# A change to a kernel

A Trainium2 kernel in raw Bass. Each change is traced through the code before it is run; then its result is given, and at the end why.

## The inputs

From the reference program:

~~~python
D_MODEL = 1024
BATCH = 1
SEQ = 1024
DEPTH = 1
HEAD_DIM = 64
N_Q_HEADS = 8
N_KV_HEADS = 2
ATTN_WIDTH = N_Q_HEADS * HEAD_DIM
KV_WIDTH = N_KV_HEADS * HEAD_DIM
CONV_WIDTH = D_MODEL - ATTN_WIDTH
MIX_WIDTH = ATTN_WIDTH + CONV_WIDTH
CONV_KERNEL = 31
WINDOW = 128
BLOCK = 128
ROPE_THETA = 10000.0
EPS = 1e-6
IN_WIDTH = ATTN_WIDTH + 2 * KV_WIDTH + ATTN_WIDTH + 2 * CONV_WIDTH + CONV_WIDTH
kernel_name = "hybrid_swa_sink_conformer_adaln"
_drawn_inputs = setup_inputs
def setup_inputs(seed: int = 0) -> dict:
    key = jax.random.key(seed)
    ks = jax.random.split(key, 16)
    f32 = jnp.float32
    n = lambda k, shape, s: jax.random.normal(k, shape, f32) * s
    return {
        "x": n(ks[0], (BATCH, SEQ, D_MODEL), 1.0),
        "c": n(ks[1], (BATCH, D_MODEL), 1.0),
        "w_ada": n(ks[2], (DEPTH, D_MODEL, 3 * D_MODEL), 0.5 * D_MODEL ** -0.5),
        "b_ada": n(ks[3], (DEPTH, 3 * D_MODEL), 0.02),
        "norm_w": 1.0 + n(ks[4], (DEPTH, D_MODEL), 0.02),
        "w_in": n(ks[5], (DEPTH, D_MODEL, IN_WIDTH), D_MODEL ** -0.5),
        "q_norm_w": 1.0 + n(ks[6], (DEPTH, HEAD_DIM), 0.02),
        "k_norm_w": 1.0 + n(ks[7], (DEPTH, HEAD_DIM), 0.02),
        "sinks": n(ks[8], (DEPTH, N_Q_HEADS), 0.5),
        "conv_w": n(ks[9], (DEPTH, CONV_KERNEL, CONV_WIDTH), CONV_KERNEL ** -0.5),
        "conv_b": n(ks[10], (DEPTH, CONV_WIDTH), 0.02),
        "ln_w": 1.0 + n(ks[11], (DEPTH, CONV_WIDTH), 0.02),
        "ln_b": n(ks[12], (DEPTH, CONV_WIDTH), 0.02),
        "w_out": n(ks[13], (DEPTH, MIX_WIDTH, D_MODEL), MIX_WIDTH ** -0.5),
    }
def setup_inputs(seed=0):
    import zlib
    import numpy as np
    out = dict(_drawn_inputs(seed))
    spreads = {}
    factors = {'b_ada': 7.04,
     'norm_w': 8.0,
     'q_norm_w': 8.0,
     'k_norm_w': 8.0,
     'sinks': 64.0,
     'conv_b': 26.486,
     'ln_w': 39.335,
     'ln_b': 40.595}
    for name, (base, spread) in spreads.items():
        noise = np.random.default_rng([zlib.crc32(name.encode()), seed]).standard_normal(out[name].shape)
        drawn = base * np.exp(spread * noise) if base else spread * noise
        out[name] = __import__('jax').numpy.asarray(drawn.astype(out[name].dtype))
    for name, factor in factors.items():
        out[name] = (out[name] * factor).astype(out[name].dtype)
    return out
~~~

## The kernel

This version passes the check below. Parts that the changes do not touch are left out, as marked.

~~~python
from contextlib import ExitStack
import numpy as np
import concourse.bass as bass
from concourse import mybir
F32 = mybir.dt.float32
F32R = mybir.dt.float32r
U8 = mybir.dt.uint8
ALU = mybir.AluOpType
ACT = mybir.ActivationFunctionType
AX = mybir.AxisListType
P = 128
D = 1024
S = 1024
HALF = 512
KT = D // P
NT = S // P
DH = 64
NH = 8
NKV = 2
GRP = NH // NKV
TAPS = 31
PAD = TAPS - 1
# ... lines 23 to 28 left out
def build(nc, x, c, w_ada, b_ada, norm_w, w_in, q_norm_w, k_norm_w, sinks,
          conv_w, conv_b, ln_w, ln_b, w_out, rope_rows, out):
    base = 16512
    def at(name, shape, dtype, offset):
        return nc.alloc_sbuf_tensor_at(name, [P] + shape, dtype, offset=base + offset)
    H_AT, W_AT, RAW_AT, XG_AT, C_AT, S_AT = 0, 65536, 131072, 143360, 176128, 201216
    Z_AT = W_AT
# ... lines 36 to 43 stand in the diff
    vrows = at("vrows", [P], F32, Z_AT)
    cwrows = at("cwrows", [512], F32, Z_AT + 512)
    h32 = at("h32", [2, HALF], F32, Z_AT + 2560)
    junk = at("junk", [D], F32, Z_AT + 6656)
    ada_acc = at("ada_acc", [2, 2, 2 * P], F32, Z_AT + 10752)
    gdiag = at("gdiag", [NT, P], F32, Z_AT + 8192)
    raw = at("raw", [3, 1024], F32, RAW_AT)
    xs = at("xs", [NT, D], F32, XG_AT)
    att = at("att", [NCT, S], F32, XG_AT)
    gb = at("gb", [NCT, S], F32, XG_AT + 16384)
    gacc = at("gacc", [D], F32, XG_AT + 16384)
    sel1 = at("sel1", [NH, P], F32, XG_AT + 16384 + 12288)
    xr = at("xr", [NT, D], F32, XG_AT)
    z = at("z", [NCT, ZW], F32, C_AT)
    cacc = at("cacc", [2, S], F32, C_AT + 4 * 4 * ZW)
    slab = at("slab", [3, KT, 2, P], F32, C_AT)
    lnbuf = at("lnbuf", [2, ZW], F32, C_AT + 2 * 4 * ZW)
    v = at("v", [5, P], F32, S_AT)
    qT = at("qT", [GRP, P], F32, S_AT + 2560)
    kT = at("kT", [2, P], F32, S_AT + 4608)
    ropr = at("ropr", [P], F32, S_AT + 5632)
    tab = at("tab", [2, 2, NKV, DH], F32, S_AT + 6144)
    gbc = at("gbc", [D], F32, S_AT)
    obuf = at("obuf", [2, HALF], F32, S_AT + 4096)
    spot = [S_AT + 8192]
    def small(name, shape, dtype=F32):
        t = at(name, shape, dtype, spot[0])
# ... lines 71 to 79 left out
    snk = small("snk", [NH])
    nsnk = small("nsnk", [NH])
# ... lines 82 to 87 left out
    rsq = small("rsq", [10])
# ... lines 89 to 92 left out
    nmx = small("nmx", [2, NH])
    sdiff = small("sdiff", [NH])
    esink = small("esink", [NH])
    psum_p = small("psum_p", [NH])
    rden = small("rden", [NH])
# ... lines 98 to 100 left out
    with ExitStack() as ctx:
        def psum(name, shape):
            return ctx.enter_context(nc.psum_tensor(name, [P] + shape, F32))
        def sem(name):
            return ctx.enter_context(nc.semaphore(name))
        pm = psum("pm", [3, HALF])
        ps = psum("ps", [2, HALF])
        tr = psum("tr", [2, HALF])
        pv = psum("pv", [HALF])
        s_vec, s_cw, s_bc = sem("s_vec"), sem("s_cw"), sem("s_bc")
        s_x = [sem(f"s_x{t}") for t in range(NT)]
        s_slab = [sem(f"s_slab{i}") for i in range(3)]
        s_raw = [sem(f"s_raw{i}") for i in range(3)]
        s_rope = sem("s_rope")
# ... lines 115 to 122 stand in the diff
        p_mean, p_var, p_bc, p_out = sem("p_mean"), sem("p_var"), sem("p_bc"), sem("p_out")
        a_cols, a_ssx, a_h32, a_hi, a_tanh = sem("a_cols"), sem("a_ssx"), sem("a_h32"), sem("a_hi"), sem("a_tanh")
        a_v, a_pt, a_exp, a_qT, a_sel = sem("a_v"), sem("a_pt"), sem("a_exp"), sem("a_qT"), sem("a_sel")
        a_pn, a_att, a_yhi, a_gbc, a_sq, a_ty = sem("a_pn"), sem("a_att"), sem("a_yhi"), sem("a_gbc"), sem("a_sq"), sem("a_ty")
        a_link = sem("a_link")
        d_cact, d_xn, d_ada, d_ab, d_hhi, d_hlo = sem("d_cact"), sem("d_xn"), sem("d_ada"), sem("d_ab"), sem("d_hhi"), sem("d_hlo")
        d_glu, d_conv, d_gp, d_gcol, d_ss, d_qn = sem("d_glu"), sem("d_conv"), sem("d_gp"), sem("d_gcol"), sem("d_ss"), sem("d_qn")
        d_cp, d_nmx, d_rden, d_gate, d_ya = sem("d_cp"), sem("d_nmx"), sem("d_rden"), sem("d_gate"), sem("d_ya")
        d_gdiag, d_s23, d_dm, d_var, d_ldiag, d_e, d_v, d_yb, d_o, d_link = (
            sem("d_gdiag"), sem("d_s23"), sem("d_dm"), sem("d_var"), sem("d_ldiag"), sem("d_e"), sem("d_v"),
            sem("d_yb"), sem("d_o"), sem("d_link"))
# ... lines 134 to 140 left out
        pieces = [(0, 0), (1, 0), (0, 1), (1, 1)] + [(u, p) for u in range(2, len(units)) for p in range(2)]
        raws = [("w", i) for i in range(10)] + [("g", i) for i in range(KT)] + [("w", i) for i in range(10, len(pieces))]
        raw_at = {key: r for r, key in enumerate(raws)}
        def transfers(u, p):
            src, c0 = units[u]
            if src is w_in:
                return 4 if GA0 <= c0 < A0 else 1
            return 2 if p == 0 else 1
        raw_due = []
        total = [0, 0, 0]
# ... lines 151 to 158 stand in the diff
        block = ctx.enter_context(nc.Block())
        @block.sync
        def _(sp):
            k0 = 0
            for vec, n in ((c, 8), (norm_w, 8), (b_ada, 24), (conv_b, 4), (ln_w, 4), (ln_b, 4)):
# ... lines 164 to 167 left out
            def load_raw(r):
                kind, i = raws[r]
                if r >= 3:
                    was, n = raws[r - 3]
                    sp.wait_ge(g_lo if was == "w" else d_gp, n + 1)
# ... lines 173 to 176 left out
                u, p = pieces[i]
                src, c0 = units[u]
                if src is w_out and p == 0:
                    for g in range(NKV):
                        sp.dma_start(raw[g * DH:(g + 1) * DH, r % 3, :].rearrange("p (k n) -> p k n", k=4),
                                     src[0, g * 256:(g + 1) * 256, c0:c0 + U].rearrange("(k p) n -> p k n", p=DH)
                                     ).then_inc(s_raw[r % 3], 16)
                    return
                if transfers(u, p) == 4:
                    for j in range(2):
                        for g in range(NKV):
                            first = GA0 + (4 * g + 2 * ((c0 - GA0) // U) + j) * DH
                            sp.dma_start(dst.rearrange("p (k j g d) -> p k j g d", k=4, j=2, g=NKV)[:, :, j, g, :],
# ... lines 190 to 205 left out
            sp.dma_start(cwrows[0:TAPS, :], conv_w[0]).then_inc(s_cw, 16)
# ... lines 207 to 210 left out
            sp.dma_start(wqk[:, 0, :], q_norm_w.to_broadcast([P, DH])).then_inc(s_bc, 16)
            sp.dma_start(wqk[:, 1, :], k_norm_w.to_broadcast([P, DH])).then_inc(s_bc, 16)
            sp.dma_start(snk[:, :], sinks.to_broadcast([P, NH])).then_inc(s_bc, 16)
# ... lines 214 to 231 left out
            while r < len(raws):
                load_raw(r)
                r += 1
                if raws[r - 1] == ("w", 27):
                    for t in range(4):
                        sp.wait_ge(g_ylo, 4)
                        sp.dma_start(xr[:, t, :], x[0, t * P:(t + 1) * P, :]).then_inc(s_xr[t], 16)
            for t in range(4, NT):
                sp.wait_ge(g_ylo, t + 1)
                sp.dma_start(xr[:, t, :], x[0, t * P:(t + 1) * P, :]).then_inc(s_xr[t], 16)
            for i in range(2 * NT):
                sp.wait_ge(g_fin, i + 1)
# ... lines 244 to 248 left out
        def _(gp):
            linked = [0]
            def link(ins):
                linked[0] += 1
                ins.then_inc(g_link, 1)
                gp.wait_ge(g_link, linked[0])
# ... lines 255 to 267 left out
            def w_lo(i):
                gp.wait_ge(a_hi, i + 1)
                slot, ks = whalf(i)
                gp.tensor_tensor(wts[:, slot, 1, ks, :],
                                 raw[:, raw_at["w", i] % 3, :].rearrange("p (k n) -> p k n", k=4),
                                 wts[:, slot, 0, ks, :].bitcast(F32), ALU.subtract).then_inc(g_lo, 1)
# ... lines 274 to 282 left out
            def tables(t):
                gp.wait_ge(s_rope, 16 * (t + 1))
                if t >= 2:
                    gp.wait_ge(g_rope, t - 1)
                cc = ropr[:, 0:DH].unsqueeze(1).to_broadcast([P, NKV, DH])
                gp.tensor_tensor(tab[:, t % 2, 0, :, :], cc, wqk[:, :, :], ALU.mult)
                for lo, other in ((0, 32), (32, 0)):
                    ss = ropr[:, DH + lo:DH + lo + 32].unsqueeze(1).to_broadcast([P, NKV, 32])
                    last = gp.tensor_tensor(tab[:, t % 2, 1, :, lo:lo + 32], ss, wqk[:, :, other:other + 32], ALU.mult)
                last.then_inc(g_tab, 1)
            def rms_qk(t):
                gp.wait_ge(d_ss, t + 1)
                if t:
                    gp.wait_ge(d_qn, t)
                link(gp.tensor_scalar(tiny[:, 0:10], ssq[:, :], 1.0 / DH, EPS, ALU.mult, ALU.add))
                gp.tensor_tensor(rsq[:, :], tiny[:, 0:10], mhalf[:, :], ALU.pow).then_inc(g_rs, 1)
            def rope(t):
                gp.wait_ge(d_qn, t + 1)
# ... lines 301 to 304 left out
                for i, part, grp, n in ((0, q, NKV, GRP), (1, k, 1, NKV)):
                    src = qk[:, part].rearrange("p (g j d) -> p g j d", g=grp, d=DH)
                    r1 = rot1[:, part].rearrange("p (j g d) -> p g j d", g=grp, d=DH)
                    r2 = rot2[:, part].rearrange("p (j g d) -> p g j d", g=grp, d=DH)
                    co = tab[:, t % 2, 0, i, :].unsqueeze(1).unsqueeze(1).to_broadcast([P, grp, n, DH])
                    gp.tensor_tensor(r1, src, co, ALU.mult)
                    for lo, other in ((0, 32), (32, 0)):
                        si = tab[:, t % 2, 1, i, lo:lo + 32].unsqueeze(1).unsqueeze(1).to_broadcast([P, grp, n, 32])
                        last = gp.tensor_tensor(r2[:, :, :, lo:lo + 32], src[:, :, :, other:other + 32], si, ALU.mult)
                link(last)
                gp.tensor_tensor(rot1[:, :], rot1[:, :], rot2[:, :], ALU.add).then_inc(g_rope, 1)
# ... lines 316 to 351 stand in the diff
                    gp.affine_select(out=sel0[:, :, :], in_=sel0[:, :, :], compare_op=ALU.is_ge, fill=FILL,
# ... lines 353 to 367 stand in the diff
                gp.wait_ge(a_yhi, k + 1)
                gp.tensor_tensor(h[:, 1, k, :], src, h[:, 0, k, :].bitcast(F32), ALU.subtract).then_inc(g_ylo, 1)
            gp.wait_ge(d_conv, 4 * TAPS)
            gp.tensor_tensor(lnbuf[:, 0, 0:S], cacc[:, 0, :], cacc[:, 1, :], ALU.add).then_inc(g_s01, 1)
            for j in range(NCT):
                y_lo(j, att[:, j, :])
            for i in range(26, 30):
                w_lo(i)
            gp.wait_ge(d_var, 1)
            link(gp.tensor_scalar(tiny[:, 0:8], ssx[:, :], 1.0 / 512, EPS, ALU.mult, ALU.add))
# ... lines 378 to 380 left out
            for i in range(2 * NT):
# ... lines 382 to 385 left out
                gp.tensor_tensor(xr[:, t, sl], xr[:, t, sl], obuf[:, i % 2, :], ALU.add).then_inc(g_fin, 1)
        @block.tensor
        def _(pe):
# ... lines 389 to 435 left out
            for k in range(KT):
# ... lines 437 to 440 left out
                if k % 4 == 0:
                    pe.wait_ge(g_lo, 2 if k == 0 else 4)
# ... lines 443 to 461 left out
            def bank(i):
                return pm[:, (i - 6) % 3, :]
            def wait_bank(i):
# ... lines 465 to 470 left out
                    pe.wait_ge(d_glu, 4)
                elif j < 16:
                    pair, part = (j - 8) // 4, (j - 8) % 4
                    if part < 2:
                        pe.wait_ge(a_tanh, 4 + 2 * pair + part + 1)
# ... lines 476 to 482 stand in the diff
            for pair in range(2):
                for slot in (2, 0):
                    if pair == 0:
                        pe.wait_ge(g_lo, split_done(2 if slot == 2 else 3))
                    for half in range(2):
                        wait_bank(use)
                        for k in range(KT):
                            last = channel_step(bank(use), slot, pair * P, half, k)
# ... lines 491 to 494 left out
            for i in range(KT):
                last = pe.matmul(tr[:, 0, i:i + 1], gacc[:, i * P:(i + 1) * P], ones[:, 0:1], start=True, stop=True)
            last.then_inc(p_gcol, 1)
            def transpose_qk(b):
                pe.wait_ge(g_rope, b + 1)
# ... lines 500 to 503 left out
                if b >= 2:
                    pe.wait_ge(a_pt, 2 * (b - 1))
                for j in range(GRP):
                    pe.transpose(tr[:, 0, j * P:(j + 1) * P], rot1[:, j * P:(j + 1) * P], ident[:, :])
                pe.transpose(tr[:, 1, 0:P], rot1[:, 512:640], ident[:, :]).then_inc(p_T, 1)
            def scores(b, jj):
                pe.wait_ge(a_qT, b + 1)
                if b == 0 and jj == 0:
                    pe.wait_ge(d_glu, 2)
                    pe.wait_ge(a_tanh, 3)
                if 2 * b + jj:
                    pe.wait_ge(a_sel, 2 * b + jj)
                if 2 * (b - 1) + jj > 0:
                    pe.wait_ge(d_cp, 2 * (b - 1) + jj)
                for jh in range(2):
                    for g in range(NKV):
                        lhs = qT[g * DH:(g + 1) * DH, 2 * jj + jh, :]
                        if b:
                            o, rhs = ps[:, g, jh * 256:(jh + 1) * 256], kT[g * DH:(g + 1) * DH, :, :]
                        else:
                            o, rhs = ps[:, g, jh * 256:jh * 256 + P], kT[g * DH:(g + 1) * DH, 0, :]
                        last = pe.matmul(o, lhs, rhs, start=True, stop=True)
                last.then_inc(p_S, 1)
            def transpose_p(b):
                pe.wait_ge(a_pn, b + 1)
                pe.wait_ge(a_qT, min(b + 2, NT))
                if b:
                    pe.wait_ge(a_pt, 2 * b)
                s = sel1 if b % 2 else sel0
                for g in range(NKV):
                    for j in range(GRP):
                        last = pe.transpose(tr[:, g, j * P:(j + 1) * P], s[:, (j // 2) * 4 + g * 2 + j % 2, :], ident[:, :])
                    last.then_inc(p_PT, 1)
            def times_v(b, g):
                pe.wait_ge(g_mask, 2 * b + g + 1)
                pe.wait_ge(a_v, b + 1)
                if b:
                    pe.wait_ge(a_att, b)
# ... lines 542 to 575 stand in the diff
                        if part == 0:
                            o = bank(i).rearrange("p (s n) -> p s n", s=2)
                            w_hi, w_lo = wts[:, 2:4, 0, k, :], wts[:, 2:4, 1, k, :]
                        else:
                            o = bank(i)[:, 0:256]
                            w_hi, w_lo = wts[:, 1, 0, k, :], wts[:, 1, 1, k, :]
                        x_hi, x_lo = h[:, 0, k, ts], h[:, 1, k, ts]
                        pe.matmul(o, x_hi, w_hi, start=(k == 0), stop=False)
                        pe.matmul(o, x_hi, w_lo, start=False, stop=False)
                        last = pe.matmul(o, x_lo, w_hi, start=False, stop=(k == KT - 1))
                    last.then_inc(p_main, 1)
            def gate_row():
                pe.wait_ge(d_gdiag, 1)
                pe.wait_ge(a_pt, 2 * NT)
                for half in range(2):
                    last = pe.matmul(tr[:, half, :], ones[:, :], gdiag[:, 4 * half:4 * half + 4, :], start=True, stop=True)
                last.then_inc(p_gbc, 1)
            for m in range(2 * NCT):
                n = NT + m
                for half in range(2):
                    i = 32 + 2 * m + half
                    for k in range(KT):
                        attention_step(n, half * KT + k)
                        if m == 5 and half == 0 and k == 0:
# ... lines 600 to 607 stand in the diff
            pe.wait_ge(d_s23, 1)
            pe.wait_ge(d_cp, 14)
            for half in range(2):
                sl = slice(half * HALF, (half + 1) * HALF)
                for i in range(2):
                    last = pe.matmul(ps[:, half, :], ones[:, :], lnbuf[:, i, sl], start=(i == 0), stop=(i == 1))
            last.then_inc(p_mean, 1)
            obanks = [tr[:, 0, :], tr[:, 1, :], pm[:, 0, :], pm[:, 1, :], pm[:, 2, :]]
            def out_step(i, k):
# ... lines 617 to 619 left out
                w = [wts[:, 0:4:3, part, k, :] if n == 0 else wts[:, 1:3, part, k, :] for part in range(2)]
# ... lines 621 to 623 left out
            pe.wait_ge(g_lo, split_done(12))
            for i in range(5):
# ... lines 626 to 629 left out
                for k in range(NCT):
                    if i == 0:
                        pe.wait_ge(g_ylo, k + 1)
# ... lines 633 to 648 left out
            for i in range(2 * NT):
                if i >= 5:
                    pe.wait_ge(d_o, i - 4)
                if i == NT:
                    pe.wait_ge(g_lo, split_done(14))
                for k in range(NCT if i < 5 else 0, KT):
                    if i == 0:
                        pe.wait_ge(g_ylo, k + 1)
# ... lines 657 to 659 left out
        def _(act):
            linked = [0]
            def link(ins):
                linked[0] += 1
                ins.then_inc(a_link, 1)
                act.wait_ge(a_link, linked[0])
            act.wait_ge(p_rows, 1)
            act.activation(cols[:, :], pv[:, 0:52], ACT.Copy).then_inc(a_cols, 1)
# ... lines 668 to 674 left out
            def w_hi(i):
                u, _ = pieces[i]
                r = raw_at["w", i]
                act.wait_ge(s_raw[r % 3], raw_due[r])
                if free[u]:
                    act.wait_ge(p_main, free[u])
                slot, ks = whalf(i)
                act.activation(wts[:, slot, 0, ks, :], raw[:, r % 3, :].rearrange("p (k n) -> p k n", k=4),
                               ACT.Copy).then_inc(a_hi, 1)
# ... lines 684 to 716 left out
            w_hi(4)
            w_hi(5)
            tanh_g(0, 1, ps[:, 1, :], 4)
            tanh_g(1, 1, pm[:, 0, :], 6)
            for i in range(6, 10):
                w_hi(i)
# ... lines 723 to 725 left out
            for i in range(10, 14):
                w_hi(i)
            def bank(i):
                return pm[:, (i - 6) % 3, :]
            def squares_v(t):
                act.wait_ge(p_main, 16 + 2 * t + 2)
                if t:
                    act.wait_ge(g_rope, t)
                    act.wait_ge(d_ss, t)
                if t >= 5:
# ... lines 736 to 757 stand in the diff
                    act.wait_ge(p_S, 2 * b)
                act.activation(qT[:, :, :], tr[:, 0, :].rearrange("p (j n) -> p j n", j=GRP), ACT.Copy)
                act.activation(kT[:, b % 2, :], tr[:, 1, 0:P], ACT.Copy).then_inc(a_qT, 1)
            def copy_scores(b, jj):
                s = sel1 if b % 2 else sel0
                act.wait_ge(p_S, 2 * b + jj + 1)
                if b >= 2 and jj == 0:
                    act.wait_ge(p_PT, 2 * (b - 2) + 2)
                src = ps[:, :, :].rearrange("p g (j s n) -> p (g j) s n", j=2, s=2)[:, :, b % 2, :]
                act.activation(s[:, 4 * jj:4 * jj + 4, :], src, ACT.Copy).then_inc(a_sel, 1)
            def normalize(b):
                s = sel1 if b % 2 else sel0
                act.wait_ge(d_rden, b + 1)
                for i in range(NH):
                    last = act.activation(s[:, i, :], s[:, i, :], ACT.Copy, scale=rden[:, i:i + 1])
                last.then_inc(a_pn, 1)
            def copy_att(b):
                act.wait_ge(p_PV, 2 * b + 2)
                act.activation(att[:, :, b * P:(b + 1) * P], pv[:, :].rearrange("p (j n) -> p j n", j=GRP),
                               ACT.Copy).then_inc(a_att, 1)
            def tanh_gate(m, half):
                i = 32 + 2 * m + half
                act.wait_ge(p_main, i + 1)
# ... lines 781 to 786 stand in the diff
                else:
                    if m > NCT:
                        act.wait_ge(d_ya, 2 * (m - NCT - 1) + half + 1)
                    dst = obuf[:, half, :]
# ... lines 791 to 825 stand in the diff
                if n == 13:
                    act.wait_ge(p_gbc, 1)
                    act.wait_ge(p_PV, 16)
# ... lines 829 to 835 stand in the diff
            act.wait_ge(p_main, 48)
            for j in range(NCT):
                act.wait_ge(d_ya, 2 * j + 2)
                y_hi(j, att[:, j, :])
            conv_out = [cacc[:, 0, :], cacc[:, 1, :], z[:, 0, 0:S], z[:, 1, 0:S]]
# ... lines 841 to 847 left out
            for i in range(26, 30):
                w_hi(i)
# ... lines 850 to 858 left out
        def _(dve):
            linked = [0]
            def link(ins):
                linked[0] += 1
                ins.then_inc(d_link, 1)
                dve.wait_ge(d_link, linked[0])
            dve.wait_ge(a_cols, 2)
            link(dve.scalar_tensor_tensor(out=cact[:, :], in0=cact[:, :], scalar=1.0, in1=cols[:, C_C:C_C + KT],
                                          op0=ALU.add, op1=ALU.mult))
            dve.tensor_scalar(cact[:, :], cact[:, :], 0.5, None, ALU.mult).then_inc(d_cact, 1)
# ... lines 869 to 872 left out
            def normalize_x(t):
                dve.tensor_scalar(xs[:, t, :], xs[:, t, :], rsx[:, t:t + 1], None, ALU.mult).then_inc(d_xn, 1)
            def ada_sums(k):
# ... lines 876 to 880 left out
                for i in range(3):
                    for ch in range(2):
# ... lines 883 to 887 left out
                        else:
                            dve.wait_ge(d_ada, 6 * k + 2 * i + ch - 1)
                            ins = dve.scalar_tensor_tensor(out=acc, in0=src, scalar=cact[:, ct:ct + 1], in1=acc,
                                                           op0=ALU.mult, op1=ALU.add)
                        ins.then_inc(d_ada, 1)
            def ada_finish(k):
                dve.wait_ge(p_ada, k + 1)
                b = pv if k % 2 == 0 else ps[:, 1, :]
                dve.scalar_tensor_tensor(out=modA[:, k:k + 1], in0=b[:, 1:2], scalar=bs1[:, k:k + 1],
                                         in1=cols[:, C_NW + k:C_NW + k + 1], op0=ALU.add, op1=ALU.mult).then_inc(d_ab, 1)
                dve.tensor_tensor(modB[:, k:k + 1], b[:, 0:1], cols[:, C_SH + k:C_SH + k + 1], ALU.add).then_inc(d_ab, 1)
# ... lines 899 to 925 left out
            def glu(i, half, src, use, n_tanh):
# ... lines 927 to 929 left out
                dve.scalar_tensor_tensor(out=z[:, i, sl], in0=z[:, i, sl], scalar=1.0, in1=src,
                                         op0=ALU.add, op1=ALU.mult).then_inc(d_glu, 1)
            done = [0]
            def conv(n):
                for s in range(done[0], done[0] + n):
                    g, j = s // TAPS, s % TAPS
                    if j == 0:
                        dve.wait_ge(d_link, linked[0])
                        dve.wait_ge(d_glu, 4 * g + 4)
                        if g == 1:
                            dve.wait_ge(d_conv, 2 * TAPS)
                    for e in range(2):
                        i = 2 * g + e
                        acc = cacc[:, e, :] if g == 0 else z[:, e, 0:S]
                        src = z[:, i, j:j + S]
                        if j == 0:
                            ins = dve.tensor_scalar(acc, src, cw[:, i, 0:1], cols[:, C_CB + i:C_CB + i + 1],
                                                    ALU.mult, ALU.add)
                        else:
                            dve.wait_ge(d_conv, 2 * s + e - 1)
                            ins = dve.scalar_tensor_tensor(out=acc, in0=src, scalar=cw[:, i, j:j + 1], in1=acc,
                                                           op0=ALU.mult, op1=ALU.add)
                        ins.then_inc(d_conv, 1)
                done[0] += n
# ... lines 954 to 958 left out
            def gate_sum(i):
                r = raw_at["g", i]
                dve.wait_ge(s_raw[r % 3], raw_due[r])
                if i == 0:
                    dve.wait_ge(p_xT, 16)
                    ins = dve.tensor_scalar(gacc[:, :], raw[:, r % 3, :], cact[:, i:i + 1], None, ALU.mult)
                else:
                    dve.wait_ge(d_gp, i)
                    ins = dve.scalar_tensor_tensor(out=gacc[:, :], in0=raw[:, r % 3, :], scalar=cact[:, i:i + 1],
                                                   in1=gacc[:, :], op0=ALU.mult, op1=ALU.add)
                ins.then_inc(d_gp, 1)
            conv(2)
            for i in range(4):
                gate_sum(i)
                conv(1)
            glu(2, 0, pm[:, (10 - 6) % 3, :], 10, 5)
            conv(1)
            gate_sum(4)
            glu(2, 1, pm[:, (11 - 6) % 3, :], 11, 6)
            for i in range(5, 8):
                conv(1)
                gate_sum(i)
            conv(2)
            glu(3, 0, pm[:, (14 - 6) % 3, :], 14, 7)
            conv(2)
            glu(3, 1, pm[:, (15 - 6) % 3, :], 15, 8)
            dve.wait_ge(p_gcol, 1)
            dve.tensor_tensor(gcol[:, :], tr[:, 0, 0:KT], cols[:, C_GT:C_GT + KT], ALU.add).then_inc(d_gcol, 1)
            def bank(i):
                return pm[:, (i - 6) % 3, :]
            def sum_squares(t):
                dve.wait_ge(a_v, t + 1)
                if t:
                    dve.wait_ge(g_rs, t)
# ... lines 993 to 1006 stand in the diff
                src = ps[:, :, :].rearrange("p g (j s n) -> p (g j) s n", j=2, s=2)[:, :, 1 - b % 2, :]
                dve.copy_predicated(s[:, 4 * jj:4 * jj + 4, :], later[:, :].unsqueeze(1).to_broadcast([P, 4, P]),
                                    src).then_inc(d_cp, 1)
            def row_max(b):
                s = sel1 if b % 2 else sel0
                if b == 0:
# ... lines 1013 to 1028 stand in the diff
                sl = slice(half * HALF, (half + 1) * HALF)
                dve.wait_ge(a_tanh, 8 + 2 * m + half + 1)
                dst = gb[:, m, sl] if m < NCT else obuf[:, half, :]
                dve.scalar_tensor_tensor(out=dst, in0=dst, scalar=1.0, in1=bank(i), op0=ALU.add,
                                         op1=ALU.mult).then_inc(d_gate, 1)
                if m >= NCT:
                    j = m - NCT
                    dve.wait_ge(d_gate, 2 * m + half + 1)
                    dve.wait_ge(a_att, NT)
                    dve.tensor_tensor(att[:, j, sl], att[:, j, sl], obuf[:, half, :], ALU.mult).then_inc(d_ya, 1)
            plan = [3, 3, 1, 1, 1, 1, 1, 1, 1, 1, 1, 1, 3, 3, 0, 0]
# ... lines 1040 to 1064 stand in the diff
                    dve.wait_ge(g_rope, NT)
                    dve.wait_ge(p_T, NT)
# ... lines 1067 to 1073 stand in the diff
            dve.tensor_tensor(lnbuf[:, 1, 0:S], conv_out[2], conv_out[3], ALU.add).then_inc(d_s23, 1)
            dve.wait_ge(p_mean, 1)
            for ct in range(NCT):
                dve.scalar_tensor_tensor(out=conv_out[ct], in0=ps[:, :, :].rearrange("p a n -> p (a n)"),
                                         scalar=-1.0 / 512, in1=conv_out[ct], op0=ALU.mult, op1=ALU.add).then_inc(d_dm, 1)
# ... lines 1079 to 1081 left out
            dve.tensor_tensor(lnbuf[:, 0, 0:S].rearrange("p (t n) -> p t n", t=NT),
                              ident[:, :].unsqueeze(1).to_broadcast([P, NT, P]),
                              rsx[:, :].unsqueeze(2).to_broadcast([P, NT, P]), ALU.mult).then_inc(d_ldiag, 1)
            dve.wait_ge(p_bc, 1)
            for ct in range(NCT):
                e = conv_out[ct]
                dve.wait_ge(a_sq, ct + 1)
                dve.tensor_tensor(e, e, ps[:, :, :].rearrange("p a n -> p (a n)"), ALU.mult).then_inc(d_e, 1)
                dve.wait_ge(a_ty, ct + 1)
                link(dve.tensor_scalar(e, e, lnc[:, 2, ct:ct + 1], lnc[:, 3, ct:ct + 1], ALU.mult, ALU.add))
                link(dve.scalar_tensor_tensor(out=lnbuf[:, 1, 0:S], in0=lnbuf[:, 1, 0:S], scalar=1.0, in1=e,
                                              op0=ALU.add, op1=ALU.mult))
                dve.tensor_tensor(gb[:, ct, :], gb[:, ct, :], lnbuf[:, 1, 0:S], ALU.mult).then_inc(d_yb, 1)
            obanks = [tr[:, 0, :], tr[:, 1, :], pm[:, 0, :], pm[:, 1, :], pm[:, 2, :]]
            for i in range(2 * NT):
                n = i // NT
                dve.wait_ge(p_out, i + 1)
                if i >= 2:
                    dve.wait_ge(g_fin, i - 1)
                dve.tensor_tensor(obuf[:, i % 2, :], obanks[i % 5], gbc[:, n * HALF:(n + 1) * HALF],
                                  ALU.mult).then_inc(d_o, 1)
# ... lines 1103 to 1119 left out
~~~

## The check

Each version is built for the chip and then run in the instruction-level simulator with its race detector on. The run must end, and the outputs must be finite and agree with the reference within bounds. A version can fail by a data race, a semaphore race, a deadlock, NaN or inf, wrong values, a read of memory that it has not written, or a refusal by the build. The simulator fills memory that was never written with NaN and refuses most reads of bytes that still belong to an earlier tile.

## Change 1, to the kernel above

~~~diff
--- before.py
+++ after.py
@@ -36,8 +36,8 @@
     h = at("h", [2, KT, S], F32R, H_AT)
     wts = at("wts", [4, 2, KT, U], F32R, W_AT)
     sel0 = at("sel0", [NH, P], F32, Z_AT)
-    pcur = at("pcur", [GRP, P], F32, Z_AT + 4096)
-    pprev = at("pprev", [GRP, P], F32, Z_AT + 6144)
+    pcur = [at("pcur0", [GRP, P], F32, Z_AT + 4096), at("pcur1", [GRP, P], F32, XG_AT + 24576)]
+    pprev = [at("pprev0", [GRP, P], F32, Z_AT + 6144), at("pprev1", [GRP, P], F32, XG_AT + 26624)]
     qk = at("qk", [10 * DH], F32, Z_AT + 8192)
     rot1 = at("rot1", [10 * DH], F32, Z_AT + 10752)
     rot2 = at("rot2", [10 * DH], F32, Z_AT + 13312)
@@ -115,8 +115,8 @@
         s_xr = [sem(f"s_xr{t}") for t in range(NT)]
         s_out = sem("s_out")
         g_const, g_rsx, g_lo, g_tab = sem("g_const"), sem("g_rsx"), sem("g_lo"), sem("g_tab")
-        g_sd, g_rs, g_mask, g_rope = sem("g_sd"), sem("g_rs"), sem("g_mask"), sem("g_rope")
-        g_den, g_blk0, g_ylo, g_fin, g_link = sem("g_den"), sem("g_blk0"), sem("g_ylo"), sem("g_fin"), sem("g_link")
+        g_rs, g_mask, g_rope = sem("g_rs"), sem("g_mask"), sem("g_rope")
+        g_blk0, g_ylo, g_fin, g_link = sem("g_blk0"), sem("g_ylo"), sem("g_fin"), sem("g_link")
         g_s01, g_rstd = sem("g_s01"), sem("g_rstd")
         p_rows, p_xT, p_ada, p_main = sem("p_rows"), sem("p_xT"), sem("p_ada"), sem("p_main")
         p_gcol, p_gbc, p_T, p_S, p_PT, p_PV = sem("p_gcol"), sem("p_gbc"), sem("p_T"), sem("p_S"), sem("p_PT"), sem("p_PV")
@@ -151,8 +151,8 @@
         for r, (kind, i) in enumerate(raws):
             total[r % 3] += 16 * (transfers(*pieces[i]) if kind == "w" else 1)
             raw_due.append(total[r % 3])
-        def split_done(u):
-            return max(i for i, (w, _) in enumerate(pieces) if w == u) + 1
+        def split_done(u, p=1):
+            return pieces.index((u, p)) + 1
         def whalf(i):
             u, p = pieces[i]
             return slots[u], slice(4 * p, 4 * p + 4)
@@ -316,36 +316,22 @@
             def masks(b, g):
                 gp.wait_ge(a_pt, 2 * b + g + 1)
                 if b:
-                    gp.affine_select(out=pprev[:, :, :], in_=pcur[:, :, :], compare_op=ALU.is_gt, fill=0.0,
+                    gp.affine_select(out=pprev[g][:, :, :], in_=pcur[g][:, :, :], compare_op=ALU.is_gt, fill=0.0,
                                      base=0, pattern=[[0, GRP], [-1, P]], channel_multiplier=1).then_inc(g_link, 1)
                     linked[0] += 1
                     gp.wait_ge(g_link, linked[0])
-                gp.affine_select(out=pcur[:, :, :], in_=pcur[:, :, :], compare_op=ALU.is_ge, fill=0.0,
+                gp.affine_select(out=pcur[g][:, :, :], in_=pcur[g][:, :, :], compare_op=ALU.is_ge, fill=0.0,
                                  base=0, pattern=[[0, GRP], [1, P]], channel_multiplier=-1).then_inc(g_mask, 1)
-            def sink_diff(b):
-                gp.wait_ge(d_nmx, b + 1)
-                if b:
-                    gp.wait_ge(a_exp, b)
-                gp.tensor_tensor(sdiff[:, :], nmx[:, b % 2, :], snk[:, :], ALU.add).then_inc(g_sd, 1)
-            def denominator(b):
-                gp.wait_ge(a_exp, b + 1)
-                gp.tensor_tensor(psum_p[:, :], psum_p[:, :], esink[:, :], ALU.add).then_inc(g_den, 1)
             tables(0)
             for i in range(10, 14):
                 w_lo(i)
             for n in range(12):
-                b2, b3, b4, t = n - 2, n - 3, n - 4, n - 1
-                if 0 <= b3 < NT:
-                    sink_diff(b3)
+                b2, b4, t = n - 2, n - 4, n - 1
+                if 0 <= b4 < NT:
+                    masks(b4, 0)
+                    masks(b4, 1)
                 if 0 <= t < NT:
                     rms_qk(t)
-                if 0 <= b4 < NT:
-                    masks(b4, 0)
-                if 0 <= b4 < NT:
-                    masks(b4, 1)
-                if 0 <= b3 < NT:
-                    denominator(b3)
-                if 0 <= t < NT:
                     rope(t)
                 if b2 == 0:
                     gp.wait_ge(a_sel, 2)
@@ -353,15 +339,9 @@
                                      base=0, pattern=[[0, NH], [-1, P]], channel_multiplier=1).then_inc(g_blk0, 1)
                 if n + 1 < NT:
                     tables(n + 1)
-                if n == 7:
-                    for i in range(14, 18):
-                        w_lo(i)
-                if n == 8:
-                    w_lo(18)
-                    w_lo(19)
-                if n == 10:
-                    w_lo(20)
-                    w_lo(21)
+                if 7 <= n < 11:
+                    w_lo(2 * n)
+                    w_lo(2 * n + 1)
             for i in range(22, 26):
                 w_lo(i)
             def y_lo(k, src):
@@ -476,7 +456,7 @@
                     else:
                         pe.wait_ge(d_glu, 4 + 2 * pair + part - 1)
                 elif j < 32:
-                    pe.wait_ge(d_qn, (j - 16) // 2 + 1)
+                    pe.wait_ge(a_v, (j - 16) // 2 + 1)
                 else:
                     pe.wait_ge(d_gate, j - 31)
             use = 8
@@ -542,34 +522,34 @@
                 else:
                     pe.wait_ge(d_glu, 3)
                 o = pv[g * DH:(g + 1) * DH, :]
-                last = pe.matmul(o, v[:, b % 5, g * DH:(g + 1) * DH], pcur[:, :, :], start=True, stop=(b == 0))
+                last = pe.matmul(o, v[:, b % 5, g * DH:(g + 1) * DH], pcur[g][:, :, :], start=True, stop=(b == 0))
                 if b:
-                    last = pe.matmul(o, v[:, (b - 1) % 5, g * DH:(g + 1) * DH], pprev[:, :, :], start=False, stop=True)
+                    last = pe.matmul(o, v[:, (b - 1) % 5, g * DH:(g + 1) * DH], pprev[g][:, :, :], start=False, stop=True)
                 last.then_inc(p_PV, 1)
             def attention_step(n, s):
                 new, old = n - 2, n - 4
                 if 0 <= old < NT:
                     if s == 0:
                         transpose_p(old)
+                    if s == 4:
+                        times_v(old, 0)
                     if s == 6:
-                        times_v(old, 0)
-                    if s == 15:
                         times_v(old, 1)
                 if 0 <= new < NT:
-                    if s == 9:
+                    if s == 5:
                         transpose_qk(new)
+                    if s == 8:
+                        scores(new, 0)
                     if s == 12:
-                        scores(new, 0)
-                    if s == 15:
                         scores(new, 1)
             pe.wait_ge(g_lo, split_done(5))
             for t in range(NT):
                 ts = slice(t * P, (t + 1) * P)
                 for part in range(2):
                     i = 16 + 2 * t + part
-                    if t == 0 and part == 1:
-                        pe.wait_ge(g_lo, split_done(6))
                     for k in range(KT):
+                        if t == 0 and part == 1 and k % 4 == 0:
+                            pe.wait_ge(g_lo, split_done(6, k // 4))
                         attention_step(t, part * KT + k)
                         if k == 0:
                             wait_bank(i)
@@ -600,8 +580,8 @@
                             gate_row()
                         if k == 0:
                             wait_bank(i)
-                            if half == 0 and m % 2 == 0:
-                                pe.wait_ge(g_lo, split_done(7 + m // 2))
+                        if half == 0 and m % 2 == 0 and k % 4 == 0:
+                            pe.wait_ge(g_lo, split_done(7 + m // 2, k // 4))
                         last = channel_step(bank(i), (1 + m // 2) % 3, (m % 2) * P, half, k)
                     last.then_inc(p_main, 1)
             pe.wait_ge(g_s01, 1)
@@ -736,22 +716,25 @@
                     act.wait_ge(p_PV, 2 * (t - 4) + 2)
                 act.activation(rot2[:, 0:512], bank(16 + 2 * t), ACT.Square)
                 act.activation(rot2[:, 512:640], bank(17 + 2 * t)[:, 0:P], ACT.Square)
+                act.activation(qk[:, 0:512], bank(16 + 2 * t), ACT.Copy)
+                act.activation(qk[:, 512:640], bank(17 + 2 * t)[:, 0:P], ACT.Copy)
                 act.activation(v[:, t % 5, :], bank(17 + 2 * t)[:, P:2 * P], ACT.Copy, scale=0.5).then_inc(a_v, 1)
             def copy_pt(b, g):
                 act.wait_ge(p_PT, 2 * b + g + 1)
-                if 2 * b + g:
-                    act.wait_ge(p_PV, 2 * b + g)
-                act.activation(pcur[:, :, :], tr[:, g, :].rearrange("p (j n) -> p j n", j=GRP), ACT.Copy).then_inc(a_pt, 1)
-            def exps(b):
+                if b:
+                    act.wait_ge(p_PV, 2 * b + g - 1)
+                act.activation(pcur[g][:, :, :], tr[:, g, :].rearrange("p (j n) -> p j n", j=GRP), ACT.Copy).then_inc(a_pt, 1)
+            def exps(b, part):
                 s = sel1 if b % 2 else sel0
-                act.wait_ge(d_nmx, b + 1)
-                act.wait_ge(g_sd, b + 1)
-                if b:
-                    act.wait_ge(d_rden, b)
-                for i in range(NH):
+                if part == 0:
+                    act.wait_ge(d_nmx, b + 1)
+                    if b:
+                        act.wait_ge(d_rden, b)
+                for i in range(4 * part, 4 * part + 4):
                     act.activation(s[:, i, :], s[:, i, :], ACT.Exp, bias=nmx[:, b % 2, i:i + 1],
                                    accum_out=psum_p[:, i:i + 1])
-                act.activation(esink[:, :], sdiff[:, :], ACT.Exp).then_inc(a_exp, 1)
+                if part == 1:
+                    act.activation(esink[:, :], sdiff[:, :], ACT.Exp).then_inc(a_exp, 1)
             def copy_qk(b):
                 act.wait_ge(p_T, b + 1)
                 if b:
@@ -781,6 +764,8 @@
                 if m < NCT:
                     if m == 0:
                         act.wait_ge(d_gcol, 1)
+                    if m == 2:
+                        act.wait_ge(p_PV, 16)
                     if m == 3:
                         act.wait_ge(p_PT, 16)
                     dst = gb[:, m, half * HALF:(half + 1) * HALF]
@@ -791,35 +776,35 @@
                 act.activation(dst, bank(i), ACT.Tanh, scale=0.5).then_inc(a_tanh, 1)
             for n in range(16):
                 t, b2, b3, b4 = n - 1, n - 2, n - 3, n - 4
-                if n > 8:
-                    tanh_gate(n - 9, 0)
+                if 0 <= b4 < NT:
+                    copy_pt(b4, 0)
+                    copy_pt(b4, 1)
+                if n > 8 and n != 11:
                     tanh_gate(n - 9, 1)
                 if 0 <= t < NT:
                     squares_v(t)
-                if 0 <= b4 < NT:
-                    copy_pt(b4, 0)
                 if 0 <= b3 < NT:
-                    exps(b3)
-                if 0 <= b4 < NT:
-                    copy_pt(b4, 1)
+                    exps(b3, 0)
                 if 0 <= b2 < NT:
                     copy_qk(b2)
+                if 0 <= b3 < NT:
+                    exps(b3, 1)
+                if 0 <= b2 < NT:
                     copy_scores(b2, 0)
+                if 0 <= b4 < NT:
+                    copy_att(b4)
+                if n == 11:
+                    tanh_gate(2, 0)
+                    tanh_gate(2, 1)
                 if 0 <= b3 < NT:
                     normalize(b3)
                 if 0 <= b2 < NT:
                     copy_scores(b2, 1)
-                if 0 <= b4 < NT:
-                    copy_att(b4)
-                if n == 7:
-                    for i in range(14, 18):
-                        w_hi(i)
-                if n == 8:
-                    w_hi(18)
-                    w_hi(19)
-                if n == 10:
-                    w_hi(20)
-                    w_hi(21)
+                if n >= 8 and n != 10:
+                    tanh_gate(n - 8, 0)
+                if 7 <= n < 11:
+                    w_hi(2 * n)
+                    w_hi(2 * n + 1)
                 if n == 12:
                     w_hi(22)
                     w_hi(23)
@@ -829,7 +814,6 @@
                     act.activation(gbc[:, :].rearrange("p (a n) -> p a n", a=2), tr[:, :, :], ACT.Copy).then_inc(a_gbc, 1)
                     w_hi(24)
                     w_hi(25)
-            tanh_gate(7, 0)
             tanh_gate(7, 1)
             def y_hi(k, src):
                 act.activation(h[:, 0, k, :], src, ACT.Copy).then_inc(a_yhi, 1)
@@ -993,14 +977,9 @@
                 dve.tensor_reduce(ssq[:, :], rot2[:, :].rearrange("p (h d) -> p h d", d=DH), AX.X, ALU.add).then_inc(d_ss, 1)
             def normalize_qk(t):
                 dve.wait_ge(g_rs, t + 1)
-                if t:
-                    dve.wait_ge(g_rope, t)
-                dve.tensor_tensor(qk[:, 0:512].rearrange("p (h d) -> p h d", d=DH),
-                                  bank(16 + 2 * t).rearrange("p (h d) -> p h d", d=DH),
-                                  rsq[:, 0:NH].unsqueeze(2).to_broadcast([P, NH, DH]), ALU.mult)
-                dve.tensor_tensor(qk[:, 512:640].rearrange("p (h d) -> p h d", d=DH),
-                                  bank(17 + 2 * t)[:, 0:P].rearrange("p (h d) -> p h d", d=DH),
-                                  rsq[:, NH:NH + NKV].unsqueeze(2).to_broadcast([P, NKV, DH]), ALU.mult).then_inc(d_qn, 1)
+                heads = qk[:, :].rearrange("p (h d) -> p h d", d=DH)
+                dve.tensor_tensor(heads, heads, rsq[:, :].unsqueeze(2).to_broadcast([P, NH + NKV, DH]),
+                                  ALU.mult).then_inc(d_qn, 1)
             def previous_keys(b, jj):
                 s = sel1 if b % 2 else sel0
                 dve.wait_ge(a_sel, 2 * b + jj + 1)
@@ -1013,16 +992,18 @@
                     dve.wait_ge(g_blk0, 1)
                 else:
                     dve.wait_ge(d_cp, 2 * b)
-                if b >= 2:
-                    dve.wait_ge(a_exp, b - 1)
+                if b:
+                    dve.wait_ge(a_exp, b)
                 link(dve.tensor_reduce(nmx[:, b % 2, :], s[:, :, :], AX.X, ALU.max, negate=True))
-                m = nmx[:, b % 2, :].rearrange("p (jj g jh) -> p jj g jh", jj=2, g=2)
-                dve.tensor_tensor(m, m, nsnk_v, ALU.min).then_inc(d_nmx, 1)
-            nsnk_v = nsnk[:, :].rearrange("p (g jj jh) -> p jj g jh", g=2, jj=2)
+                m = nmx[:, b % 2, :].rearrange("p (jj g jh) -> p jj g jh", jj=2, g=NKV)
+                link(dve.tensor_tensor(m, m, nsnk[:, :].rearrange("p (g jj jh) -> p jj g jh", g=NKV, jj=2), ALU.min))
+                dve.tensor_tensor(sdiff[:, :].rearrange("p (jj g jh) -> p jj g jh", jj=2, g=NKV), m,
+                                  snk[:, :].rearrange("p (g jj jh) -> p jj g jh", g=NKV, jj=2), ALU.add).then_inc(d_nmx, 1)
             def denominators(b):
-                dve.wait_ge(g_den, b + 1)
+                dve.wait_ge(a_exp, b + 1)
                 if b:
                     dve.wait_ge(a_pn, b)
+                link(dve.tensor_tensor(psum_p[:, :], psum_p[:, :], esink[:, :], ALU.add))
                 dve.reciprocal(rden[:, :], psum_p[:, :]).then_inc(d_rden, 1)
             def gate(m, half):
                 i = 32 + 2 * m + half
@@ -1040,25 +1021,26 @@
             rest = 2 * TAPS - done[0]
             for n in range(16):
                 t, b2, b3 = n - 1, n - 2, n - 3
+                if n == 11:
+                    gate(2, 0)
                 if n > 8:
-                    gate(n - 9, 0)
                     gate(n - 9, 1)
                 if 0 <= t < NT:
                     conv(min(1, 2 * TAPS - done[0]))
                     sum_squares(t)
                     conv(min(1, 2 * TAPS - done[0]))
                     normalize_qk(t)
-                if 0 <= b2 < NT:
-                    conv(min(1, 2 * TAPS - done[0]))
-                    if b2:
-                        previous_keys(b2, 0)
                 if 0 <= b3 < NT:
                     denominators(b3)
                 if 0 <= b2 < NT:
+                    if b2:
+                        previous_keys(b2, 0)
                     conv(min(1, 2 * TAPS - done[0]))
                     if b2:
                         previous_keys(b2, 1)
                     row_max(b2)
+                if n >= 8 and n != 10:
+                    gate(n - 8, 0)
                 conv(min(plan[n], 2 * TAPS - done[0]))
                 if n == 12:
                     dve.wait_ge(p_PT, 16)
@@ -1067,7 +1049,6 @@
                     dve.tensor_tensor(gdiag[:, :, :], ident[:, :].unsqueeze(1).to_broadcast([P, KT, P]),
                                       gcol[:, :].unsqueeze(2).to_broadcast([P, KT, P]), ALU.mult).then_inc(d_gdiag, 1)
             conv(2 * TAPS - done[0])
-            gate(7, 0)
             gate(7, 1)
             conv_out = [cacc[:, 0, :], cacc[:, 1, :], z[:, 0, 0:S], z[:, 1, 0:S]]
             dve.wait_ge(d_conv, 4 * TAPS)
~~~

### Trace

1. The diff, hunk by hunk.
   - `pcur`/`pprev` become lists. Copy 0 stays at Z_AT+4096/+6144; copy 1 goes to XG_AT+24576/+26624, 2048 bytes each.
   - `g_sd` and `g_den` go.
   - `split_done` gains a piece argument.
   - GpSimd: masks use `[g]`, `sink_diff`/`denominator` go, both masks run first in each n, and `w_lo(2n)`, `w_lo(2n+1)` run for n=7..10.
   - PE: QKV banks are released by `a_v`; PV steps move to s=4 and 6, transpose to 5, scores to 8 and 12; `g_lo` waits are per half unit.
   - ACT: Q/K copied to `qk`, `copy_pt` waits `p_PV` one lower, `exps` splits, gates move earlier, and m=2 waits `p_PV` 16.
   - DVE: `normalize_qk` in place, `sdiff` and the denominator sum computed here, conv and gates reordered.

2. Do the new buffers overlap live data? `pcur1` is XG+24576..26624 and `pprev1` 26624..28672. `sel1` starts at 16384+12288=28672, so they touch but do not overlap. `gacc` is 16384..20480. `xs` tile 6 shares the bytes, but its transposes precede `transpose_p(0)` on PE, and the first write waits `p_PT` 2. `gb[:,2]` is exactly 24576..28672. Its first writer, `tanh_gate(2,0)`, waits `p_PV` 16; PV reads of both buffers and the masks before them are then complete. Closed.

3. Is the weaker `copy_pt` wait enough? Before writing `pcur[g]` for b, `times_v(b-1,g)` must be done. It is PV number 2(b-1)+g+1 = 2b+g-1, the value waited. For b=1 this gives 1 and 2; for b=7, 13 and 14. `masks` overwrites `pprev[g]` only after `a_pt` 2b+g+1, which carries the same order, and PV waits `g_mask` 2b+g+1. For b=0 `pprev` is neither written nor read. Closed.

4. The `tr` banks. `transpose_p(b)` at s=0 waits `a_pt` 2b and `a_qT` min(b+2,8), so ACT has emptied the previous contents. `transpose_qk(b)` at s=5 waits `a_pt` 2(b-1), both copies of block b-2. Group 1 is written to `tr[:,1]` while ACT reads `tr[:,0]`, different banks; the Trainium skill's PSUM page makes bank and quadrant the unit of collision. `pv` stays guarded by `a_att`.

5. `qk` hand-over. ACT writes `qk` in `squares_v(t)` after `g_rope` t, so `rope(t-1)` has finished reading. The last ACT instruction increments `a_v`, and ACT is strict FIFO by the TensorE page. `sum_squares` waits `a_v` t+1 before `normalize_qk`, which also waits `g_rs` t+1. The in-place multiply has matching views: 640 = 10×64, `rsq` 10 wide. `rope(t)` waits `d_qn` t+1. `gdiag`, on the same bytes, waits `g_rope` 8 and `p_T` 8. Closed.

6. Is bank release still right without `d_qn`? DVE no longer reads these PSUM banks. For i=16+2n, presumably reusing bank job j=i-3, j=2n+13 gives `a_v` n-1; i=17+2n gives `a_v` n. Both of job j's readers precede that increment. The first is met in ACT iteration n-1, the second in ACT iteration n, whose preceding `copy_pt` needs only s=0 of PE. No cycle.

7. Softmax buffers. `row_max(b)` waits `a_exp` b, so ACT has finished with the one `sdiff` and with `nmx[b%2]`. Its three DVE steps are separated by two `link` waits, as the VectorE page demands for a same-engine read after write. `exps(b)` waits `d_nmx` b+1. `psum_p` and `esink` are summed after `a_exp` b+1, linked before the reciprocal, and rewritten only after `d_rden` b. `rden` waits `a_pn` b. All ordered.

8. Sink layout. Score slot 4jj+2g+jh belongs to head 4g+2jj+jh. The new view `"p (g jj jh) -> p jj g jh"` of `snk` reads exactly this, as the `nsnk` view already did. The shown write to `snk` is a DMA in natural order, so the new value is right by the printed lines. The old code added `snk[:, :]` flat, which disagrees for slots 2..5. Either omitted lines permute `snk`, and the new view would permute twice, or the old code had a mild fault reaching only early rows: the norm weights near 8 give scores of deviation about 64, which swamp sinks of deviation 32 once many keys exist. No printed line permutes `snk`. This remains the one open doubt.

9. Middle trip, n=5. PE s=0 `transpose_p(1)` needs `normalize(1)` from ACT n=4. ACT copies both groups, GpSimd masks both, PE does PV at s=4 and 6. `transpose_qk(3)` at s=5 needs `rope(3)` of GpSimd n=4. `rope(4)` needs the earlier transpose of `rot1`, and the masks PE needs at s=4 precede it on GpSimd. `scores(3,0)` at s=8 needs `copy_qk(3)`, reached after `exps(2,0)`. ACT then runs `exps(2,1)` and `copy_scores(3,0)`; DVE `denominators(2)` needs that exp, then `previous_keys(3,0)` releases `scores(3,1)` at s=12. `copy_att(1)` needs s=6, already passed. No cycle.

10. Gate order. ACT gives n=8:(0,0); 9:(0,1),(1,0); 10:(1,1); 11:(2,0),(2,1),(3,0); 12:(3,1),(4,0); up to 15:(6,1),(7,0), then (7,1). DVE gives the same, so `a_tanh` and `d_gate` stay sequential. Could n=11 deadlock? `tanh_gate(2,0)` needs PV 16, PE s=6 of m=3. The first half, i=38, needs `d_gate` 4 = gate(1,1), done in n=10. The second half, i=39, needs `d_gate` 5 = gate(2,0), which then follows. Closed.

11. `obuf` early? `tanh_gate(4,0)` at n=12 writes over `kT`, `ropr` and part of `qT`; half 1 writes over `tab`. ACT has already waited `p_S` 16 and `p_T` 8, the latter behind `rope(7)`. Then gate(4,0) precedes `gdiag` on DVE, but of PE's counts it needs none later than `p_main` 41, before `gate_row` at m=5. `tanh_gate(5,0)` waits `d_ya` 1 and `p_main` 43; `gate_row` precedes that on PE and `gdiag` does not wait on it. Closed.

12. Weights. `split_done(6,0)`=13, `(7,0)`=15, `(10,1)`=22; the default p=1 gives the old values. Units 7..10 are split at n=7..10 and needed at n=8, 10, 12, 14. `w_hi(20)` at n=10 can need at most finished channel groups 0 and 1, if the omitted `free` table follows slot reuse; the old code placed that piece at the same n. Later placement of 16..19 only relaxes reuse. Raw loads still follow `g_lo` in piece order. `free`, `slots` and `channel_step` are omitted.

13. Conv. Every `conv` call in the loop is bounded by the remaining steps and `conv(2 * TAPS - done[0])` finishes them, so `d_conv` still reaches 124. Fewer calls in the loop change timing only; no PE wait inside attention is on `d_conv`.

14. Weighing. No race or cycle appears. The riskiest new access is `pcur1`/`pprev1` under `gb[:,2]`, closed by `act.wait_ge(p_PV, 16)`. The remaining risk is a hidden permutation of `snk`, which would give wrong values. The printed load makes the new view correct, so a pass is forecast.

Verdict before the run: it passes the check (chance of passing: 77 in 100).

### Result

The version passed the check.

## Why change 1 passed

A near version deadlocked:

~~~text
DeadlockException: Deadlock detected!
simulate(): machine quiescent with 27 timeline(s) still parked — deadlock:
  core 0 I-2210: parked on SemWait { wait: SyncWait { sync_type: semaphore, id: 132, ant_name: Some("g_mask"), wait_mode: sem_ge_imm, wait_value: Some(15), wait_reg: None }, receive_overhead_ns: 12 }
  core 0 I-238: parked on SemWait { wait: SyncWait { sync_type: semaphore, id: 129, ant_name: Some("g_lo"), wait_mode: sem_ge_imm, wait_value: Some(21), wait_reg: None }, receive_overhead_ns: 0 }
[cut]
~~~

From that version to this one:

~~~diff
--- before.py
+++ after.py
@@ -780,5 +780,5 @@
                     copy_pt(b4, 0)
                     copy_pt(b4, 1)
-                if n > 8:
+                if n > 8 and n != 11:
                     tanh_gate(n - 9, 1)
                 if 0 <= t < NT:
@@ -794,9 +794,12 @@
                 if 0 <= b4 < NT:
                     copy_att(b4)
+                if n == 11:
+                    tanh_gate(2, 0)
+                    tanh_gate(2, 1)
                 if 0 <= b3 < NT:
                     normalize(b3)
                 if 0 <= b2 < NT:
                     copy_scores(b2, 1)
-                if n >= 8:
+                if n >= 8 and n != 10:
                     tanh_gate(n - 8, 0)
                 if 7 <= n < 11:
@@ -1019,4 +1022,6 @@
             for n in range(16):
                 t, b2, b3 = n - 1, n - 2, n - 3
+                if n == 11:
+                    gate(2, 0)
                 if n > 8:
                     gate(n - 9, 1)
@@ -1035,5 +1040,5 @@
                         previous_keys(b2, 1)
                     row_max(b2)
-                if n >= 8:
+                if n >= 8 and n != 10:
                     gate(n - 8, 0)
                 conv(min(plan[n], 2 * TAPS - done[0]))
~~~

The easiest place to break is the gate of `m == 2`. Its `gb` rows cover `pcur1` and `pprev1`, so `act.wait_ge(p_PV, 16)` must precede the write. The sixteenth PV is `times_v(7, 1)`, in PE round 11, and it depends on ACT's own `copy_pt(7, 0)` and `copy_pt(7, 1)`, issued at n=11.

The near version called `tanh_gate(n - 8, 0)` at n=10 too, so ACT met that wait one round before those copies. `times_v(7, 0)` waits `g_mask` 2·7+0+1 = 15, the value in the message. That mask needs `a_pt` 15, which parked ACT never gives. `w_hi(20)` also stood behind the wait, so `w_lo(20)` could not raise `g_lo` to 21. The second parked wait is likely the raw load behind piece 20.

Here `if n >= 8 and n != 10` defers the gate until after both copies and `copy_att(7)`, which itself waits `p_PV` 16. DVE defers `gate(2, 0)` alike. PE reaches s=6 of m=3 needing only `d_gate` 4 for job 38, given by `gate(1, 1)` at n=10; `d_gate` 5 is needed first at job 39. The rule comes from the code: an in-order engine must not wait on a count that its own later instruction feeds.

On a chip. No chip run of this version is shown, and a pass in the simulator leaves that open.

The trace in hindsight. The forecast was right. Step 10 decided it, with step 2 naming the `p_PV` 16 wait. Step 6 is false in "Both of job j's readers": with j=2n+13 the job is a K/V bank with three ACT readers (Square, Copy to `qk`, Copy to `v`); the last raises `a_v`, so the closure holds. Step 6 rested on a presumed bank table, step 12 on the omitted `free` and `slots`, step 8 on omitted lines for `snk`. The pass shows that the new `sdiff` view stays within the bounds; it does not show whether the old flat add was a fault. The bank and slot guesses led to no reported race on this run.

To carry over. When buffers are placed under a later output and guarded by a final count, check that every instruction of the waiting engine that feeds that count, directly or through other engines, is issued before the wait.
